# A change to a kernel

A Trainium2 kernel in raw Bass for eight cores. Each change is traced through the code before it is run; then its result is given, and at the end why.

## The inputs

From the reference program:

~~~python
D_MODEL = 1024
BATCH = 1
SEQ = 1024
DEPTH = 1
HEAD_DIM = 64
N_HEADS = D_MODEL // HEAD_DIM
N_HEADS_NSA = N_HEADS // 2
N_KV_NSA = 2
N_HEADS_SWA = N_HEADS - N_HEADS_NSA
N_KV_SWA = 2
MIX_WIDTH = N_HEADS * HEAD_DIM
CMP_BLOCK = 32
CMP_STRIDE = 16
CMP_HIDDEN = 4 * HEAD_DIM
SEL_BLOCK = 64
SEL_TOPN = 8
NSA_WINDOW = 512
SWA_WINDOW = 128
Q_BLOCK = 128
D_FF = 4 * D_MODEL
NORM_EPS = 1e-6
N_NSA_BRANCHES = 3
kernel_name = "hymba_nsa_swa_sink_alibi_sandwich_block"
_drawn_inputs = setup_inputs
def setup_inputs(seed: int = 0) -> dict:
    key = jax.random.key(seed)
    ks = jax.random.split(key, 16)
    n_cols = (N_HEADS_NSA * HEAD_DIM + 6 * N_KV_NSA * HEAD_DIM + N_HEADS_NSA * N_NSA_BRANCHES
              + N_HEADS_SWA * HEAD_DIM + 2 * N_KV_SWA * HEAD_DIM)
    f = jnp.float32
    nrm = lambda k, shape, s: jax.random.normal(k, shape, f) * s
    gain = lambda k: 1.0 + 0.05 * jax.random.normal(k, (DEPTH, D_MODEL), f)
    flat = CMP_BLOCK * HEAD_DIM
    return {
        "x": jax.random.normal(ks[0], (BATCH, SEQ, D_MODEL), f),
        "norm_mix_pre": gain(ks[1]),
        "w_in": nrm(ks[2], (DEPTH, D_MODEL, n_cols), D_MODEL ** -0.5),
        "cmp_pe_k": nrm(ks[3], (DEPTH, CMP_BLOCK, HEAD_DIM), 0.02),
        "cmp_w1_k": nrm(ks[4], (DEPTH, flat, CMP_HIDDEN), flat ** -0.5),
        "cmp_w2_k": nrm(ks[5], (DEPTH, CMP_HIDDEN, HEAD_DIM), CMP_HIDDEN ** -0.5),
        "cmp_pe_v": nrm(ks[6], (DEPTH, CMP_BLOCK, HEAD_DIM), 0.02),
        "cmp_w1_v": nrm(ks[7], (DEPTH, flat, CMP_HIDDEN), flat ** -0.5),
        "cmp_w2_v": nrm(ks[8], (DEPTH, CMP_HIDDEN, HEAD_DIM), CMP_HIDDEN ** -0.5),
        "sinks": nrm(ks[9], (DEPTH, N_KV_SWA, N_HEADS_SWA // N_KV_SWA), 0.5),
        "w_out": nrm(ks[10], (DEPTH, MIX_WIDTH, D_MODEL), MIX_WIDTH ** -0.5),
        "norm_mix_post": gain(ks[11]),
        "norm_mlp_pre": gain(ks[12]),
        "w_up": nrm(ks[13], (DEPTH, D_MODEL, D_FF), D_MODEL ** -0.5),
        "w_down": nrm(ks[14], (DEPTH, D_FF, D_MODEL), D_FF ** -0.5),
        "norm_mlp_post": gain(ks[15]),
    }
def setup_inputs(seed=0):
    import zlib
    import numpy as np
    out = dict(_drawn_inputs(seed))
    spreads = {}
    factors = {'cmp_pe_k': 47.694, 'cmp_pe_v': 6.3}
    for name, (base, spread) in spreads.items():
        noise = np.random.default_rng([zlib.crc32(name.encode()), seed]).standard_normal(out[name].shape)
        drawn = base * np.exp(spread * noise) if base else spread * noise
        out[name] = __import__('jax').numpy.asarray(drawn.astype(out[name].dtype))
    for name, factor in factors.items():
        out[name] = (out[name] * factor).astype(out[name].dtype)
    return out
~~~

## The kernel

This version passes the check below. Parts that the changes do not touch are left out, as marked.

~~~python
from contextlib import ExitStack
import numpy as np
import concourse.bass as bass
from concourse import mybir
F32 = mybir.dt.float32
F32R = mybir.dt.float32r
ALU = mybir.AluOpType
ACT = mybir.ActivationFunctionType
AX = mybir.AxisListType
P = 128
N_CORES = 8
D_MODEL = 1024
SEQ = 1024
KD = D_MODEL // P
NT = SEQ // P
OWN = NT - 1
HD = 64
GROUPS = 2
HPG = 4
N_HEADS = 16
N_CMP = 63
CMP_PAD = 64
N_SEL = 16
N_GATES = 24
D_FF = 4096
COLS = 512
EPS = 1e-6
NEG = -1e30
FORCED = 1e30
TAKEN = 2e30
NO_KEY = 1e25
KEY_TILES = {"sel": 8, "win": 5, "swa": 2}
KEY_AT = {"sel": 0, "win": 8, "swa": 13}
N_KEY_TILES = 15
HEADS = [("Kc", 0), ("Kw", 0), ("Ks", 0), ("Kc", 1), ("Kw", 1), ("Ks", 1)] + [(q, p) for q in ("Q1", "Q0") for p in range(4)] + [("Kl", 0), ("Kl", 1)]
PAIR = {item: m for m, item in enumerate(HEADS)}
PAIR_O = len(HEADS)
PAIR_MLP = PAIR_O + 8
MLP = ["U0", "U1"] + [s for j in range(6) for s in (f"U{j + 2}", f"D{j}")] + ["D6", "D7"]
N_PAIRS = PAIR_MLP + 4 * len(MLP)
RING = 8
PLACE = [2, 3, 4, 5, 6, 7, 2, 4, 0, 1, 5, 2, 4, 3, 0, 1] + [m % RING for m in range(PAIR_O, N_PAIRS)]
PLACE_BEFORE = [max([i for i in range(m) if PLACE[i] == PLACE[m]], default=None) for m in range(N_PAIRS)]
OUT_CHUNKS = [4, 5, 6, 7, 0, 1, 2, 3]
PROJECT = [(c, j) for js in (range(6), range(6, 8)) for c in range(2) for j in js]
RAW = ([("x", 0), ("w", 0), ("w", 1), ("w", 2), ("x", 1), ("x", 2), ("x", 3), ("w", 3), ("x", 4), ("w", 4), ("w", 5), ("x", 5), ("x", 6), ("x", 7)]
       + [("w", PAIR["Q1", p]) for p in range(4)] + [("w1", n) for n in range(4)] + [("w", PAIR["Q0", 0])]
       + [("w1", n) for n in range(4, 8)] + [("w", m) for m in range(PAIR["Q0", 1], N_PAIRS)])
FEW, MANY, BEGUN = 5, 12, 14
FIRST_W = 256
RAW_NO = {item: n for n, item in enumerate(RAW)}
RAW_GROW = RAW_NO["w", PAIR_MLP] + FEW
SPARE = {("w1", 4): 5, ("w1", 5): 6, ("w1", 6): 9, ("w1", 7): 10}
TURN = {n: i for i, n in enumerate(n for n in range(BEGUN, len(RAW)) if RAW[n] not in SPARE)}
RAW_CYCLE = [TURN[n] % FEW for n in range(RAW_GROW - FEW, RAW_GROW)] + list(range(FEW, MANY))
RAW_SLOT = [n if n < BEGUN else SPARE[item] if item in SPARE else TURN[n] % FEW if n < RAW_GROW else RAW_CYCLE[(n - RAW_GROW + FEW) % MANY]
            for n, item in enumerate(RAW)]
RAW_USE = [RAW_SLOT[:n + 1].count(RAW_SLOT[n]) for n in range(len(RAW))]
RAW_BEFORE = [max([i for i in range(n) if RAW_SLOT[i] == RAW_SLOT[n]], default=None) for n in range(len(RAW))]
C_IDENT = 0
C_TD = C_IDENT + P
C_TW = C_TD + SEQ
C_TS = C_TW + 640
C_TC = C_TS + 256
C_FORCE = C_TC + CMP_PAD
C_QS = C_FORCE + N_SEL
C_END = C_QS + N_HEADS
def slopes():
    s = (2.0 ** (-8.0 * (np.arange(N_HEADS) + 1) / N_HEADS)).astype(np.float32)
    return np.concatenate([s[0::2], s[1::2]])
# ... lines 71 to 75 left out
    def table(at, width, window):
        key = SEQ - width + np.arange(width)[None, :]
        dist = P * OWN + row - key
        c[:, at:at + width] = np.where((dist >= 0) & (dist < window) & (key >= first), -dist, NEG)
# ... lines 80 to 91 left out
FIRST = [("kv", c, half) for half in range(2) for c in range(2)]
FIRST += [("unit", (("Kw", t), ("Ks", t))) for t in (6, 7)] + [("unit", (("Kw", 4), ("Kw", 5)))]
FILLS = (FIRST + [("unit", (("Kw", 3),)), ("unit", (("Q1", OWN),)), ("key", (12, 13)), ("key", (14,)),
                  ("hidden", 0), ("gate",), ("turn_q", 8), ("turn_q", 12), ("turn_gate",), ("hidden", 1), ("key", (8, 9)), ("key", (10, 11)),
                  ("unit", (("Q0", OWN),)), ("compress",), ("turn_q", 0), ("turn_q", 4)])
SUMS_BANK = len(FIRST)
NF = len(FILLS)
FILL_OF = {part: n for n, f in enumerate(FILLS) if f[0] == "unit" for part in f[1]}
PIECES = [(t, p) for t in range(NT) for p in range(2)]
TURNED = [(t, t + 1) for t in range(0, NT, 2)]
def fill_no(*what):
    return FILLS.index(what)
DVE_ONLY = [*range(4), FILL_OF["Q0", OWN], FILL_OF["Q1", OWN], FILLS.index(("hidden", 0)), FILLS.index(("hidden", 1))]
ACT_ONLY = [FILLS.index(("gate",)), FILLS.index(("turn_gate",))]
def act_count(n):
    return sum(i not in DVE_ONLY for i in range(n + 1))
def drain_count(n):
    return sum(i not in ACT_ONLY for i in range(n + 1))
# ... lines 110 to 131 left out
USED = used_counts()
def layer(nc, xT, x_own, weights, w_gate, first_in, gains, w1, w2, pe_in, sinks, consts, out):
    SL = [float(s) for s in slopes()]
    ctx = ExitStack()
    with ctx:
# ... lines 137 to 146 left out
        def sb(name, shape, dt, at):
            return nc.alloc_sbuf_tensor_at(name, shape, dt, offset=at)
        def small(name, shape, dt=F32):
            at = spot[0]
            spot[0] = at + (4 * int(np.prod(shape[1:])) + 31) // 32 * 32
            return sb(name, shape, dt, at)
# ... lines 153 to 177 left out
        stat, std = small("stat", [P, 3]), small("std", [P, 3])
# ... lines 179 to 221 left out
        pt_lo = {which: sb(f"pt_lo{which[0]:d}{which[1]}", [P, COLS], F32R, at + (8192 if which[0] else 6144)) for which, at in parts_at.items()}
        gain = sb("gain", [P, 2, D_MODEL], F32, tile_at[0])
        gain_out = sb("gain_out", [P, D_MODEL], F32, tile_at[2] + 8192)
        x_res = sb("x_res", [P, D_MODEL], F32, z_at + 1024)
        h = sb("h", [P, D_MODEL], F32, tile_at[4])
        yg = sb("yg", [P, D_MODEL], F32, tile_at[4] + 4096)
        diag = sb("diag", [P, P], F32, z_at)
        m_hi = sb("m_hi", [P, KD, P], F32R, tile_at[4] + 8192)
        m_lo = sb("m_lo", [P, KD, P], F32R, tile_at[4] + 12288)
        r = [sb(f"r{n}", [P, COLS], F32, tile_at[6] + 2048 * n) for n in range(2)]
        u = [sb(f"u{n}", [P, COLS], F32, tile_at[6] + 4096 + 2048 * n) for n in range(2)]
        u_hi = [sb(f"u_hi{n}", [P, 4, P], F32R, tile_at[6] + 8192 + 2048 * n) for n in range(2)]
        u_lo = [sb(f"u_lo{n}", [P, 4, P], F32R, tile_at[6] + 12288 + 2048 * n) for n in range(2)]
        gg = sb("gg", [P, D_MODEL], F32, tile_at[2])
        xg = sb("xg", [P, D_MODEL], F32, tile_at[2] + 4096)
        junk = [sb(f"junk{n}", [P, COLS], F32, tile_at[1] + 2048 * n) for n in range(2)]
        y = sb("y", [P, D_MODEL], F32, tile_at[1] + 4096)
        psum = ctx.enter_context(nc.psum_tensor("psum", [P, 8 * COLS], F32))
        def bank(n, width=COLS):
            return psum[:, n * COLS:n * COLS + width]
        pt, ob = [bank(4), bank(5)], [bank(6), bank(7)]
        sums = bank(SUMS_BANK)
        pair_bank = [bank(2 + n % 2) for n in range(len(TURNED))]
        hidden_sums = [bank(FILLS.index(("hidden", kv)) % 8, 4 * (CMP_PAD + 2)).rearrange("p (h g n) -> p h g n", h=2, g=GROUPS)
                       for kv in range(2)]
        cmp_bank = bank(FILLS.index(("compress",)) % 8)
        kc_sum, vc_sum = cmp_bank[:, 0:2 * N_CMP], cmp_bank[0:N_CMP, 256:256 + P]
        def sem(name):
            return ctx.enter_context(nc.semaphore(name))
        s_raw = [sem(f"raw_loaded{n}") for n in range(BEGUN)]
        s_const, s_gw = sem("consts_loaded"), sem("gate_w_loaded")
        s_xh, s_xl, s_sq, s_sqa = sem("x_hi_ready"), sem("x_lo_ready"), sem("squares_ready"), sem("squares_added")
        s_wh, s_wl = sem("w_hi_ready"), sem("w_lo_ready")
        s_gh, s_gl = sem("gate_w_hi_ready"), sem("gate_w_lo_ready")
        s_set = sem("constants_set")
        s_x0h, s_x0l = sem("first_x_hi_ready"), sem("first_x_lo_ready")
        s_w0, s_w0h, s_w0l = sem("first_w_and_gain_loaded"), sem("first_w_hi_ready"), sem("first_w_lo_ready")
# ... lines 259 to 269 left out
        s_y, s_late, s_last_gain = sem("product_ready"), sem("gains_and_x_loaded"), sem("last_gain_loaded")
        s_pre = sem("gain_products_ready")
        s_ss, s_var, s_sd, s_rn = sem("row_squares"), sem("row_square_sum"), sem("row_std"), sem("row_rstd")
        s_yg, s_dg, s_yl = sem("y_gained"), sem("diagonal_ready"), sem("last_y_gained")
        s_h, s_yn = sem("h_ready"), sem("y_normed")
        s_mt, s_mh, s_ml = sem("m_turned"), sem("m_hi_ready"), sem("m_lo_ready")
        s_up, s_r, s_u = sem("up_ready"), sem("relu_ready"), sem("u_ready")
        s_ut, s_uh, s_ul = sem("u_turned"), sem("u_hi_ready"), sem("u_lo_ready")
        s_d, s_o, s_out = sem("down_ready"), sem("out_ready"), sem("out_stored")
        s_pc, s_za, s_vl = sem("piece_ready"), sem("a_taken_act"), sem("a_taken")
        s_tf, s_tfa, s_tfd = sem("tiles_turned"), sem("turned_taken_act"), sem("turned_taken")
        def lo_ready(m):
            return s_wl, m + 1
        USED_SEM = {"used": s_used, "product": s_y, "up": s_up, "fill": s_fill, "piece": s_pc}
        BLOCKS = [("swa", 0), ("swa", 1), ("win", 0), ("win", 1), ("cmp", 0), ("cmp", 1), ("sel", 0), ("sel", 1)]
        NB = len(BLOCKS)
        NO = {b: n for n, b in enumerate(BLOCKS)}
        width = lambda b: CMP_PAD if BLOCKS[b][0] == "cmp" else P * KEY_TILES[BLOCKS[b][0]]
        ITEMS, STEPS, ITEM_END, STEP_END, EXP_END, SCALED_END = [], [], [], [], [], []
# ... lines 289 to 298 left out
        CLOSES = [STEP_END[b] - 1 for b in range(NB) if BLOCKS[b][0] in ("swa", "sel")]
        CLOSE_NO = {t: n for n, t in enumerate(CLOSES)}
        OPENS = [min(t for t, (b, _) in enumerate(STEPS) if BLOCKS[b][1] == g and BLOCKS[b][0] != "swa") for g in range(GROUPS)]
        EARLY_STEPS = STEP_END[NO["sel", 0] - 1]
        WIN_STEPS, AFTER_WIN = STEP_END[NO["win", 0]], range(PAIR_O + 2, PAIR_O + 5)
        BANK, BANK_BEFORE = [], []
# ... lines 305 to 315 left out
        def before(where):
            return [max([i for i in range(t) if where[i] == where[t]], default=None) for t in range(len(where))]
        LAST_STEPS = STEP_END[NB - 2]
        TURN_BANK = [4 + t % 2 if t < LAST_STEPS else 2 + (t - LAST_STEPS) % 4 for t in range(len(STEPS))]
        PARTS = [(False, t % 3) if t < EARLY_STEPS else (True, t % 4) for t in range(len(STEPS))]
        TURN_BEFORE, PARTS_BEFORE = before(TURN_BANK), before(PARTS)
        def n_posts(b):
            return 11 if BLOCKS[b][0] == "cmp" else 2
        N_EARLY, N_AHEAD = 6, RING + 1
        EARLY = range(PAIR_O, PAIR_MLP + N_EARLY)
        def plan():
# ... lines 327 to 420 left out
            while left:
                best = None
                for e, ws in lists.items():
                    for rank, (w, xs) in enumerate(ws.items()):
# ... lines 425 to 428 left out
                        if any(d not in done for d in wanted):
                            continue
                        start = max([free[e]] + [done[d] + (2000 if "load" == d[0] else 210 if "PE" in (e, engine_of[d[0]]) else 140) for d in wanted])
                        if w == "scores" and BLOCKS[item_b[n]][0] != "swa":
                            start = max(start, 3000)
                        key = (start + later.get(w, 0), rank)
                        if best is None or key < best[0]:
                            best = (key, e, w, n, start)
                _, e, w, n, start = best
                free[e] = done[(w, n)] = start + cost(w, n)
                heads[w] += 1
                order[e].append((w, n))
                left -= 1
            return order
        ORDER = plan()
        ORDER["ACT"].insert(ORDER["ACT"].index(("hi", len(STEPS) - 1)) + 1, ("root_table", 0))
        ORDER["POOL"].insert(ORDER["POOL"].index(("scale", NB - 1)) + 1, ("gain_products", 0))
        N_OUTER = 4
        BEGIN = {("x", 0): COLS, ("w", 0): FIRST_W}
        PREPARE = []
        for item in RAW[:RAW_NO["x", OWN] + 1]:
            PREPARE.append(item)
            PREPARE += [("square", 0)] if item == ("w", 0) else [("square", item[1])] if item[0] == "x" and item[1] else []
        PREPARE += [("w", PAIR["Q1", p]) for p in range(4)]
        GELU_BEFORE = fill_no("key", (8, 9))
        CONVERT_BEFORE = {fill_no("hidden", 1): [PAIR["Q0", p] for p in range(4)], fill_no("key", (8, 9)): [PAIR["Kl", 0]],
                          fill_no("compress"): [PAIR["Kl", 1]]}
        LO_BEFORE = CONVERT_BEFORE
        block = ctx.enter_context(nc.Block())
        @block.sync
        def _(sp):
            def load(n):
                what, i = RAW[n]
                before = RAW_BEFORE[n]
                if n >= RAW_GROW and RAW_SLOT[n] >= FEW and before < RAW_GROW:
                    sp.wait_ge(s_S, len(ITEMS))
                if before is not None:
                    kind, j = RAW[before]
                    if kind == "x":
                        sp.wait_ge(s_xl, j + 1)
                        sp.wait_ge(s_sq, j + 1)
                    elif kind == "w":
                        sp.wait_ge(*lo_ready(j))
                    elif j % 4 < 3:
                        sp.wait_ge(s_hp, 3 * (j // 4) + j % 4 + 1)
                    else:
                        sp.wait_ge(s_fill, fill_no("hidden", j // 4) + 1)
                src = {"x": xT, "w": weights, "w1": w1}[what][i]
                at = FIRST_W if (what, i) == ("w", 0) else 0
                sp.dma_start(raw[RAW_SLOT[n]][:, at:], src[:, at:]).then_inc(s_raw[RAW_SLOT[n]], 16)
            sp.dma_start(raw[0][:], xT[0]).then_inc(s_raw[0], 16)
            for n in range(1, BEGUN):
                load(n)
            for dst, at, n in ((qtab, C_QS, N_HEADS), (ident, C_IDENT, P), (t_s, C_TS, 256), (t_c, C_TC, CMP_PAD), (force, C_FORCE, N_SEL),
                               (t_w, C_TW, 640)):
                sp.dma_start(dst[:], consts[:, at:at + n]).then_inc(s_const, 16)
            sp.dma_start(sink[:], sinks).then_inc(s_const, 16)
            sp.dma_start(pe_sb[:], pe_in).then_inc(s_const, 16)
            sp.dma_start(gw_raw[:], w_gate).then_inc(s_gw, 16)
            for n in range(BEGUN, RAW_NO["w1", 4]):
                load(n)
            sp.wait_ge(s_rstd, 1)
            for n in range(RAW_NO["w1", 4], RAW_NO["w1", 7] + 1):
                load(n)
            sp.wait_ge(s_fill, len(FIRST))
            sp.dma_start(w2_sb[:], w2).then_inc(s_w2, 16)
            for n in range(RAW_NO["w1", 7] + 1, RAW_NO["w", PAIR_O + FEW]):
                load(n)
            sp.wait_ge(s_pc, PIECES.index((1, 1)) + 1)
            sp.dma_start(t_d[:], consts[:, C_TD:C_TD + SEQ]).then_inc(s_td, 16)
            load(RAW_NO["w", PAIR_O + FEW])
            sp.wait_ge(s_tr, STEP_END[NO["win", 1]])
            sp.dma_start(x_res[:], x_own).then_inc(s_late, 16)
            sp.wait_ge(s_sc, len(ITEMS))
            sp.dma_start(gain[:], gains[:, 0:2, :]).then_inc(s_late, 16)
            for n in range(RAW_NO["w", PAIR_O + FEW] + 1, len(RAW)):
                load(n)
            sp.wait_ge(s_tr, STEP_END[NO["sel", 0]])
            sp.dma_start(gain_out[:], gains[:, 2, :]).then_inc(s_last_gain, 16)
            for c in range(2):
                sp.wait_ge(s_o, c + 1)
                sp.dma_start(out[:, c * COLS:(c + 1) * COLS], y[:, c * COLS:(c + 1) * COLS]).then_inc(s_out, 16)
            sp.wait_ge(s_out, 32)
        @block.tensor
        def _(pe):
            def three(dst, a_hi, a_lo, m, part, first, last, cols=COLS):
                hi, lo = (w[PLACE[m]][:].rearrange("p a c -> p (a c)")[:, part * cols:(part + 1) * cols] for w in (w_hi, w_lo))
                pe.matmul(dst, a_hi, hi, start=first, stop=False)
                pe.matmul(dst, a_lo, hi, start=False, stop=False)
                return pe.matmul(dst, a_hi, lo, start=False, stop=last)
            def turn_into(dst, z):
                return pe.transpose(dst, z.rearrange("p e d -> p (e d)"), ident[:])
            def kv_product(n, k, x_part, w, start=False, stop=False):
                _, c, half = FIRST[n]
                at = (k % 4) * 256 + c * P
                return pe.matmul(bank(n).rearrange("p (t q) -> p t q", q=P),
                                 w[PLACE[PAIR["Kc", k // 4]]][:].rearrange("p a c -> p (a c)")[:, at:at + P],
                                 x[:, 4 * half:4 * half + 4, x_part, k, :], start=start, stop=stop)
            def products(n, ks):
                for k in ks:
# ... lines 529 to 563 left out
            def turn_keys(dst, i, z):
                for g in range(GROUPS):
                    last = turn_into(dst[:, (2 * i + g) * P:(2 * i + g + 1) * P], z[:, g])
                return last
            def taken(n):
                if n in ACT_ONLY:
                    pe.wait_ge(s_act, act_count(n))
                else:
                    pe.wait_ge(s_drain, drain_count(n))
# ... lines 573 to 588 left out
            def compress():
                pe.wait_ge(s_w2, 16)
                pe.wait_ge(s_hid, 4)
                for hh in range(2):
                    pe.matmul(kc_sum, w2_sb[:, 0, hh, :], hid[0][:, hh].rearrange("p g n -> p (g n)"), start=(hh == 0), stop=(hh == 1))
                for g in range(GROUPS):
                    for hh in range(2):
                        last = pe.matmul(vc_sum[:, g * HD:(g + 1) * HD], hid[1][:, hh, g, :], w2_sb[:, 1, hh, 0:HD],
                                         start=(hh == 0), stop=(hh == 1))
                return last
# ... lines 599 to 645 left out
            def free(n):
                taken(max(i for i in range(NF) if i % 8 == n))
            def piece(n):
                t, p = PIECES[n]
                pe.wait_ge(*lo_ready(PAIR["Kl", p]))
                if p == 0 and t % 2 == 0:
                    if t >= 4:
                        pe.wait_ge(s_tfd, t // 2 - 1)
                    else:
                        free(2 + t // 2)
                for k in range(4 * p, 4 * p + 4):
                    last = three(pair_bank[t // 2][:, 256 * (t % 2):256 * (t % 2) + 256], x[:, t, 0, k, :], x[:, t, 1, k, :],
                                 PAIR["Kl", p], k % 4, k == 0 and t % 2 == 0, k == KD - 1 and t % 2 == 1, 256)
                last.then_inc(s_pc, 1)
            def turn_selected(n):
                pe.wait_ge(s_vl, n + 1)
                for i, t in enumerate(TURNED[n]):
                    last = turn_keys(pair_bank[n], i, z_l[t])
                last.then_inc(s_tf, 1)
# ... lines 665 to 710 left out
            def weigh(t):
# ... lines 712 to 718 left out
                if kind == "cmp":
                    last = pe.matmul(ob[g], vc[:, g, :], pct[:], start=t in OPENS, stop=False)
                else:
                    both = v[:, KEY_AT[kind] + kt, g].rearrange("p e d -> p (e d)")
                    pe.matmul(ob[g], both, pt_hi[PARTS[t]][:], start=(kind == "swa" and kt == 0) or t in OPENS, stop=False)
                    last = pe.matmul(ob[g], both, pt_lo[PARTS[t]][:], start=False, stop=t in CLOSES)
                last.then_inc(s_pv, 1)
            def project(n):
                c, j = PROJECT[n]
                m, k = PAIR_O + n // 2, OUT_CHUNKS[j]
                pe.wait_ge(*lo_ready(m))
                pe.wait_ge(s_sc, len(ITEMS))
                pe.wait_ge(s_oev, j // 2 + 1)
                last = three(bank(c), qa[:, 2 * k, :], qa[:, 2 * k + 1, :], m, n % 2, j == 0, j == KD - 1)
                if j == KD - 1:
                    last.then_inc(s_y, 1)
                elif n % 2:
                    last.then_inc(s_used, 1)
            for what, n in ORDER["PE"]:
                {"scores": scores, "turn": turn, "weigh": weigh, "project": project, "piece": piece, "turn_keys": turn_selected}[what](n)
            pe.wait_ge(s_pre, 2)
            for part, (src, diagonal) in enumerate(((xg, ident), (yg, diag))):
                for c in range(2):
                    if part:
                        pe.wait_ge(s_yg, c + 1)
                        pe.wait_ge(s_dg, 1)
                    for j in range(4):
                        last = pe.matmul(pt[c][:, j * P:(j + 1) * P], src[:, (4 * c + j) * P:(4 * c + j + 1) * P], diagonal[:],
                                         start=(part == 0 and j == 0), stop=(part == 1 and j == 3))
                    if part:
                        last.then_inc(s_mt, 1)
            def turn_u(j):
                pe.wait_ge(s_u, j + 1)
                if j >= 2:
                    pe.wait_ge(s_ul, j - 1)
                else:
                    pe.wait_ge(s_ml, j + 1)
                for f in range(4):
                    last = pe.transpose(pt[j % 2][:, f * P:(f + 1) * P], u[j % 2][:, f * P:(f + 1) * P], ident[:])
                last.then_inc(s_ut, 1)
            for n, name in enumerate(MLP):
                j = int(name[1:])
                m0 = PAIR_MLP + 4 * n
                if name[0] == "U":
                    if j >= 2:
                        pe.wait_ge(s_r, j - 1)
                    for k in range(KD):
                        if k % 2 == 0:
                            pe.wait_ge(*lo_ready(m0 + k // 2))
                        if j == 0 and k % 4 == 0:
                            pe.wait_ge(s_ml, k // 4 + 1)
                        last = three(bank(2 + j % 2), m_hi[:, k, :], m_lo[:, k, :], m0 + k // 2, k % 2, k == 0, k == KD - 1)
                        if k in (1, 3, 5):
                            last.then_inc(s_used, 1)
                    last.then_inc(s_up, 1)
                    if j:
                        turn_u(j - 1)
                else:
                    pe.wait_ge(s_ul, j + 1)
                    if j < 7:
                        for f in range(4):
                            pe.wait_ge(*lo_ready(m0 + f))
                            for c in range(2):
                                last = three(ob[c], u_hi[j % 2][:, f, :], u_lo[j % 2][:, f, :], m0 + f, c, j == 0 and f == 0, False)
                            last.then_inc(s_used, 1)
                            if j == 6 and f == 1:
                                turn_u(7)
                    else:
                        for c in range(2):
                            for f in range(4):
                                pe.wait_ge(*lo_ready(m0 + f))
                                last = three(ob[c], u_hi[j % 2][:, f, :], u_lo[j % 2][:, f, :], m0 + f, c, False, f == 3)
                            last.then_inc(s_d, 1)
        @block.scalar
        def _(act):
            copy = lambda dst, src, **kw: act.activation(dst, src, ACT.Copy, **kw)
            def convert(m):
                n = RAW_NO["w", m]
                act.wait_ge(s_raw[RAW_SLOT[n]], 16 * RAW_USE[n])
                if PLACE_BEFORE[m] is not None:
                    kind, count = USED[PLACE_BEFORE[m]]
                    act.wait_ge(USED_SEM[kind], count)
                if m in AFTER_WIN:
                    act.wait_ge(s_tr, WIN_STEPS)
                elif PAIR_O + 2 <= m < PAIR_MLP:
                    act.wait_ge(s_pv, EARLY_STEPS)
                at = BEGIN.get(("w", m), 0)
                copy(w_hi[PLACE[m]][:].rearrange("p a c -> p (a c)")[:, at:], raw[RAW_SLOT[n]][:, at:]).then_inc(s_wh, 1)
            act.dma_start(first_w[:], first_in).then_inc(s_w0, 16)
            act.wait_ge(s_set, 1)
# ... lines 809 to 811 left out
            act.wait_ge(s_raw[0], 16)
            copy(x[:, 0:4, 0, 0, :], tiles(raw[0][:, 0:BEGIN["x", 0]]), scale=gain_k[:, 0:1]).then_inc(s_x0h, 1)
            copy(w_hi[PLACE[0]][:, 0, 0:FIRST_W], first_w[:, 0:FIRST_W]).then_inc(s_w0h, 1)
            for what, i in PREPARE:
                if what == "w":
# ... lines 817 to 819 left out
                if what == "x":
                    act.wait_ge(s_raw[slot], 16 * RAW_USE[RAW_NO["x", i]])
                    at = BEGIN.get((what, i), 0)
                    copy(x[:, at // P:, 0, i, :], tiles(raw[slot][:, at:]), scale=gain_k[:, i:i + 1]).then_inc(s_xh, 1)
                else:
                    if i >= 3:
                        act.wait_ge(s_sqa, i - 2)
                    act.activation(sq[i % 2][:] if i else sq_sum[:], raw[slot][:], ACT.Square).then_inc(s_sq, 1)
            act.wait_ge(s_gw, 16)
            copy(gw_hi[:], gw_raw[:]).then_inc(s_gh, 1)
            for half in range(2):
                act.wait_ge(s_sum, half + 1)
                act.activation(std_all[:, half * COLS:(half + 1) * COLS], sums, ACT.Sqrt, bias=eps[:], scale=1.0 / D_MODEL).then_inc(s_std, 1)
            act.wait_ge(s_rstd, 1)
            twice = lambda ap: ap.rearrange("p (a d) -> p a d", d=HD).unsqueeze(2).to_broadcast([P, ap.shape[1] // HD, 2, HD])
            values = lambda ap: ap.rearrange("p (g d) -> p g d", d=HD)
            def keys_hi(tiles, src):
                return copy(k_hi[:, tiles[0]:tiles[0] + len(tiles)].rearrange("p t g k -> p (t g k)"), src[:, 0:256 * len(tiles)])
            def gelu():
                act.wait_ge(s_drain, drain_count(fill_no("hidden", 1)))
                for kv in range(2):
                    for hh in range(2):
                        part = hid[kv][:, hh]
                        act.activation(part, part, ACT.Gelu_apprx_tanh, bias=bias[:, kv, hh:hh + 1]).then_inc(s_hid, 1)
            for n, what in enumerate(FILLS):
                for m in CONVERT_BEFORE.get(n, []):
# ... lines 846 to 852 left out
                if what[0] == "compress":
                    copy(kc_hi[:, :, 0:N_CMP], kc_sum.rearrange("p (g n) -> p g n", g=2)).then_inc(s_act, 1)
                elif what[0] == "unit":
                    for i, (name, t) in enumerate(what[1]):
# ... lines 857 to 863 left out
                elif what[0] == "gate":
                    copy(turned_gate[:], src[0:N_GATES, 0:P]).then_inc(s_act, 1)
                elif what[0] == "turn_gate":
                    act.activation(gate[:], src[:, 0:N_GATES], ACT.Sigmoid, scale=rstd[:, OWN:OWN + 1]).then_inc(s_act, 1)
                else:
                    copy(qa[:, what[1]:what[1] + 4, :].rearrange("p h q -> p (h q)"), src).then_inc(s_act, 1)
            def a_hi(n):
                act.wait_ge(s_pc, PIECES.index((TURNED[n][1], 1)) + 1)
                for i, t in enumerate(TURNED[n]):
                    src, by = pair_bank[n][:, 256 * i:256 * i + 256], rstd[:, t:t + 1]
                    copy(z_l[t][:], twice(src[:, 0:P]), scale=by)
                    last = copy(v[:, t, :, 0, :], values(src[:, P:2 * P]), scale=by)
                last.then_inc(s_za, 1)
            def selected_hi(n):
                act.wait_ge(s_tf, n + 1)
                keys_hi(TURNED[n], pair_bank[n]).then_inc(s_tfa, 1)
            def exp_item(n):
                b, head = ITEMS[n]
                kind, g = BLOCKS[b]
                act.wait_ge(s_sc, n + 1)
                for j in (range(HPG) if head is None else [head]):
                    p = probc[g][:, j * CMP_PAD:(j + 1) * CMP_PAD] if head is None else prob[kind, g][j][:]
                    act.activation(p, p, ACT.Exp, bias=nmax[:, b, j:j + 1], scale=-1.0,
                                   accum_out=den[:, b, j:j + 1]).then_inc(s_exp, 1)
                if kind == "swa" and head == HPG - 1:
                    act.wait_ge(s_ns, g + 1)
                    act.activation(esink[:, b, :], esink[:, b, :], ACT.Exp).then_inc(s_exp, 1)
            def turned_hi(t):
                b, kt = STEPS[t]
                act.wait_ge(s_tr, t + 1)
                if PARTS_BEFORE[t] is not None:
                    act.wait_ge(s_pv, PARTS_BEFORE[t] + 1)
                if BLOCKS[b][0] == "cmp":
                    if BLOCKS[b][1]:
                        act.wait_ge(s_pv, STEP_END[NO["cmp", 0]])
                    copy(pct[:, 0:256], bank(TURN_BANK[t])[0:CMP_PAD, 0:256]).then_inc(s_hi, 1)
                else:
                    copy(pt_hi[PARTS[t]][:], bank(TURN_BANK[t])).then_inc(s_hi, 1)
            def mixed_copy(t):
                kind, g = BLOCKS[STEPS[t][0]]
                act.wait_ge(s_pv, t + 1)
                if CLOSE_NO[t]:
                    act.wait_ge(s_oev, CLOSE_NO[t])
                src = ob[g][0:HD, :].rearrange("p (c e q) -> p e c q", c=2, e=2)
                for e in range(2):
                    last = copy(mixed[e * HD:(e + 1) * HD], src[:, e])
                last.then_inc(s_oa, 1)
            def mixed_hi(t):
                kind, g = BLOCKS[STEPS[t][0]]
                act.wait_ge(s_om, CLOSE_NO[t] + 1)
                h0 = (8 if kind == "swa" else 0) + g * HPG
                copy(qa[:, h0:h0 + HPG:2, :], mixed[:]).then_inc(s_oh, 1)
            def root_table(_):
                act.activation(std[:, 0:1], rstd[:, 0:1], ACT.Sqrt)
            for what, n in ORDER["ACT"]:
                {"root_table": root_table, "exp": exp_item, "hi": turned_hi, "out_copy": mixed_copy, "out_hi": mixed_hi, "a_hi": a_hi, "keys_hi": selected_hi, "w_hi": convert}[what](n)
            def row_squares(n, src):
                if n >= 2:
                    act.wait_ge(s_ss, n - 1)
                act.activation(junk[n % 2][:], src, ACT.Square, accum_out=ss[:, n:n + 1]).then_inc(s_ss, 1)
            def root(n):
                act.wait_ge(s_ss, 2 * n + 2)
                act.wait_ge(s_var, n + 1)
                act.activation(std[:, n:n + 1], ss[:, 2 * n + 1:2 * n + 2], ACT.Sqrt, bias=stat[:, n:n + 1], scale=1.0 / D_MODEL).then_inc(s_sd, 1)
            for c in range(2):
                act.wait_ge(s_y, c + 1)
                row_squares(c, bank(c))
            root(0)
            for c in range(2):
                act.wait_ge(s_mt, c + 1)
                copy(m_hi[:, 4 * c:4 * c + 4, :].rearrange("p k q -> p (k q)"), pt[c]).then_inc(s_mh, 1)
            for m in range(PAIR_MLP + N_EARLY, PAIR_MLP + N_AHEAD):
                convert(m)
            for c in range(2):
                act.wait_ge(s_h, c + 1)
                row_squares(2 + c, h[:, c * COLS:(c + 1) * COLS])
            root(1)
            act.wait_ge(s_rn, 2)
            def turned_u_hi(j):
                act.wait_ge(s_ut, j + 1)
                if j >= 2:
                    act.wait_ge(*[(USED_SEM[k], c) for k, c in [USED[PAIR_MLP + 4 * MLP.index(f"D{j - 2}") + 3]]][0])
                copy(u_hi[j % 2][:].rearrange("p f q -> p (f q)"), pt[j % 2]).then_inc(s_uh, 1)
            for n, name in enumerate(MLP):
                j = int(name[1:])
                m = PAIR_MLP + 4 * n + RING
                for p in range(4):
                    if p == 2 and name == "D6":
                        turned_u_hi(7)
                    if p == (0 if name == "U0" else 3) and name[0] == "U":
                        act.wait_ge(s_up, j + 1)
                        if j >= 2:
                            act.wait_ge(s_u, j - 1)
                        act.activation(r[j % 2][:], bank(2 + j % 2), ACT.Relu, scale=stat[:, 1:2]).then_inc(s_r, 1)
                        if j:
                            turned_u_hi(j - 1)
                    if PAIR_MLP + N_AHEAD <= m + p < N_PAIRS:
                        convert(m + p)
            for c in range(2):
                act.wait_ge(s_d, c + 1)
                row_squares(4 + c, ob[c])
            root(2)
        @block.vector
        def _(dve):
            TT, STT, TS = dve.tensor_tensor, dve.scalar_tensor_tensor, dve.tensor_scalar
            f32 = lambda ap: ap.bitcast(F32)
            chain = [0]
            def link(ins):
                ins.then_inc(s_dc, 1)
                chain[0] += 1
                dve.wait_ge(s_dc, chain[0])
            def convert(m):
                at = BEGIN.get(("w", m), 0)
                dve.wait_ge(s_wh, m + 1)
                TT(w_lo[PLACE[m]][:].rearrange("p a c -> p (a c)")[:, at:], raw[RAW_SLOT[RAW_NO["w", m]]][:, at:],
                   f32(w_hi[PLACE[m]][:]).rearrange("p a c -> p (a c)")[:, at:], ALU.subtract).then_inc(s_wl, 1)
            dve.memset(eps[:], EPS)
            dve.memset(ones[:], 1.0)
# ... lines 982 to 986 left out
            def x_lo(i, first, end):
                own = slice(first // P, end // P)
                return STT(x[:, own, 1, i, :], tiles(raw[RAW_SLOT[RAW_NO["x", i]]][:, first:end]), gain_k[:, i:i + 1], f32(x[:, own, 0, i, :]),
                           ALU.mult, ALU.subtract)
# ... lines 991 to 993 left out
            first = slice(0, FIRST_W)
            TT(w_lo[PLACE[0]][:, 0, first], first_w[:, first], f32(w_hi[PLACE[0]][:, 0, first]), ALU.subtract).then_inc(s_w0l, 1)
            for what, i in PREPARE:
                if what == "w":
# ... lines 998 to 1001 left out
                elif i:
                    dve.wait_ge(s_sq, i + 1)
                    if i >= 2:
                        dve.wait_ge(s_sqa, i - 1)
                    TT(sq_sum[:], sq_sum[:], sq[i % 2][:], ALU.add).then_inc(s_sqa, 1)
            dve.wait_ge(s_gh, 1)
            TT(gw_lo[:], gw_raw[:], f32(gw_hi[:]), ALU.subtract).then_inc(s_gl, 1)
            dve.wait_ge(s_const, 16 * 8)
            link(TS(nsink[:], sink[:], -1.0, None, ALU.mult))
            def kv_rows(n):
                _, c, half = FIRST[n]
                dve.wait_ge(s_fill, n + 1)
                tokens = lambda ap: ap.rearrange("p (n q e) -> p e q n", n=32, e=2)
                for g in range(GROUPS):
                    rows = slice(g * HD, (g + 1) * HD)
                    for e in range(2):
                        last = TT(zkv[e * HD:(e + 1) * HD, :, 2 * c + g, 1 + 32 * half:33 + 32 * half], tokens(bank(n)[rows, :])[:, e],
                                  tokens(rstd_all[rows, half * COLS:(half + 1) * COLS])[:, e], ALU.mult)
                last.then_inc(s_drain, 1)
            def all_factors(half):
                cols = slice(half * COLS, (half + 1) * COLS)
                dve.wait_ge(s_std, half + 1)
                dve.reciprocal(rstd_all[:, cols], std_all[:, cols]).then_inc(s_rall, 1)
                dve.wait_ge(s_rall, half + 1)
            all_factors(0)
            kv_rows(0)
# ... lines 1028 to 1037 left out
            def values_lo(t, tile, src):
                return STT(v[:, tile, :, 1, :], values(src), rstd[:, t:t + 1], f32(v[:, tile, :, 0, :]), ALU.mult, ALU.subtract)
            def keys_lo(tiles, src):
                flat = lambda ap: ap[:, tiles[0]:tiles[0] + len(tiles)].rearrange("p t g k -> p (t g k)")
                return TT(flat(k_lo), src[:, 0:256 * len(tiles)], f32(flat(k_hi)), ALU.subtract)
            for n, what in enumerate(FILLS):
# ... lines 1044 to 1046 left out
                if what[0] == "hidden":
                    kv = what[1]
                    dve.wait_ge(s_fill, n + 1)
                    dve.tensor_copy(hid[kv][:], hidden_sums[kv][:, :, :, 1:1 + N_CMP])
                    dve.tensor_reduce(bias[:, kv, :], hidden_sums[kv][:, :, 0, 0:CMP_PAD + 1:CMP_PAD], AX.X, ALU.add).then_inc(s_drain, 1)
                    continue
                if n in (FILL_OF["Q0", OWN], FILL_OF["Q1", OWN]):
                    dve.wait_ge(s_fill, n + 1)
                    i = int(what[1][0][0][1])
                    TT(z_q[i][:], src.rearrange("p (h d) -> p h d", d=HD).unsqueeze(2).to_broadcast([P, 8, 2, HD]),
                       rq[:, 8 * i:8 * i + 8].unsqueeze(2).unsqueeze(3).to_broadcast([P, 8, 2, HD]), ALU.mult).then_inc(s_drain, 1)
                    continue
                if n < 2 or n in ACT_ONLY:
# ... lines 1060 to 1076 left out
            def a_lo(n):
                dve.wait_ge(s_za, n + 1)
                for i, t in enumerate(TURNED[n]):
                    last = values_lo(t, t, pair_bank[n][:, 256 * i + P:256 * i + 2 * P])
                last.then_inc(s_vl, 1)
            def selected_lo(n):
                dve.wait_ge(s_tfa, n + 1)
                keys_lo(TURNED[n], pair_bank[n]).then_inc(s_tfd, 1)
            def score_item(n):
# ... lines 1086 to 1102 left out
                if kind == "swa" and head == HPG - 1:
                    dve.wait_ge(s_sc, n + 1)
                    TT(esink[:, b, :], nmax[:, b, :], sink[:, g * HPG:(g + 1) * HPG], ALU.add).then_inc(s_ns, 1)
            def post(x):
                b, k = x
# ... lines 1108 to 1151 left out
            def turned_lo(t):
                b, kt = STEPS[t]
                dve.wait_ge(s_hi, t + 1)
                if BLOCKS[b][0] == "cmp":
                    dve.tensor_copy(pct[:, 256:COLS], bank(TURN_BANK[t])[0:CMP_PAD, 256:COLS]).then_inc(s_lo, 1)
                else:
                    TT(pt_lo[PARTS[t]][:], bank(TURN_BANK[t]), f32(pt_hi[PARTS[t]][:]), ALU.subtract).then_inc(s_lo, 1)
            def mixed_add(t):
                g = BLOCKS[STEPS[t][0]][1]
                src = ob[g][HD:P, :].rearrange("p (c e q) -> p e c q", c=2, e=2)
                dve.wait_ge(s_oa, CLOSE_NO[t] + 1)
                for e in range(2):
                    rows = slice(e * HD, (e + 1) * HD)
                    last = TT(mixed[rows], src[:, e], mixed[rows], ALU.add)
                last.then_inc(s_om, 1)
            for what, n in ORDER["DVE"]:
                {"take": score_item, "post": post, "lo": turned_lo, "out_mix": mixed_add,
                 "a_lo": a_lo, "keys_lo": selected_lo, "w_lo": convert}[what](n)
            def first_half(n):
                dve.wait_ge(s_ss, 2 * n + 1)
                TS(stat[:, n:n + 1], ss[:, 2 * n:2 * n + 1], 1.0 / D_MODEL, EPS, ALU.mult, ALU.add).then_inc(s_var, 1)
            def row_rstd(n):
                dve.wait_ge(s_sd, n + 1)
                dve.reciprocal(stat[:, n:n + 1], std[:, n:n + 1]).then_inc(s_rn, 1)
                dve.wait_ge(s_rn, n + 1)
            half = [slice(0, COLS), slice(COLS, D_MODEL)]
            dve.wait_ge(s_pre, 2)
            for c in range(2):
                dve.wait_ge(s_ss, c + 1)
                if c == 0:
                    first_half(0)
                TT(yg[:, half[c]], bank(c), gg[:, half[c]], ALU.mult).then_inc(s_yg, 1)
            row_rstd(0)
            TS(diag[:], ident[:], stat[:, 0:1], None, ALU.mult).then_inc(s_dg, 1)
            for c in range(2):
                dve.wait_ge(s_mh, c + 1)
                TT(m_lo[:, 4 * c:4 * c + 4, :].rearrange("p k q -> p (k q)"), pt[c],
                   f32(m_hi[:, 4 * c:4 * c + 4, :]).rearrange("p k q -> p (k q)"), ALU.subtract).then_inc(s_ml, 1)
            for c in range(2):
                STT(y[:, half[c]], bank(c), stat[:, 0:1], gain[:, 0, half[c]], ALU.mult, ALU.mult).then_inc(s_yn, 1)
            for m in range(PAIR_MLP + N_EARLY, PAIR_MLP + N_AHEAD):
                convert(m)
            first_half(1)
            row_rstd(1)
            def turned_u_lo(j):
                dve.wait_ge(s_uh, j + 1)
                TT(u_lo[j % 2][:].rearrange("p f q -> p (f q)"), pt[j % 2], f32(u_hi[j % 2][:]).rearrange("p f q -> p (f q)"),
                   ALU.subtract).then_inc(s_ul, 1)
            for n, name in enumerate(MLP):
                j = int(name[1:])
                m = PAIR_MLP + 4 * n + RING
                for p in range(4):
                    if name[0] == "U" and j and p == 3:
                        turned_u_lo(j - 1)
                    if p == 2 and name == "D6":
                        turned_u_lo(7)
                    if PAIR_MLP + N_AHEAD <= m + p < N_PAIRS:
                        convert(m + p)
            dve.wait_ge(s_last_gain, 16)
            for c in range(2):
                dve.wait_ge(s_ss, 5 + c)
                if c == 0:
                    first_half(2)
                TT(y[:, half[c]], ob[c], gain_out[:, half[c]], ALU.mult).then_inc(s_yl, 1)
            row_rstd(2)
            dve.wait_ge(s_yl, 2)
            for c in range(2):
                STT(y[:, half[c]], y[:, half[c]], stat[:, 2:3], h[:, half[c]], ALU.mult, ALU.add).then_inc(s_o, 1)
        @block.gpsimd
        def _(pool):
            pool.wait_ge(s_const, 16 * 8)
            pool.wait_ge(s_sqa, KD - 1)
            for kv in range(2):
                for late in range(2):
                    pool.tensor_copy(zkv[:, :, 2 * kv:2 * kv + 2, (CMP_PAD + 1) * late],
                                     pe_sb[:, kv, 8 * late:8 * late + 8].unsqueeze(2).to_broadcast([P, 8, GROUPS])).then_inc(s_emb, 1)
            def scale(b):
                kind, g = BLOCKS[b]
                pool.wait_ge(s_post, b + 1)
                if kind == "cmp":
                    pool.wait_ge(s_td, 16)
                    pool.tensor_tensor(wmask[g][:].rearrange("p (j t) -> p j t", t=HD), t_d[:].rearrange("p (j t) -> p j t", t=HD),
                                       selmask[:, g, :].unsqueeze(2).to_broadcast([P, N_SEL, HD]), ALU.add).then_inc(s_wm, 1)
                else:
                    for j in range(HPG):
                        pr = prob[kind, g][j][:]
                        last = pool.tensor_scalar(pr, pr, rgate[:, b, j:j + 1], 0.0, ALU.mult, ALU.add)
                    last.then_inc(s_p, 1)
            def mixed_lo(t):
                kind, g = BLOCKS[STEPS[t][0]]
                pool.wait_ge(s_oh, CLOSE_NO[t] + 1)
                h0 = (8 if kind == "swa" else 0) + g * HPG
                pool.tensor_tensor(qa[:, h0 + 1:h0 + HPG:2, :], mixed[:], qa[:, h0:h0 + HPG:2, :].bitcast(F32),
                                   ALU.subtract).then_inc(s_oev, 1)
            def gain_products(_):
                pool.wait_ge(s_late, 32)
                pool.wait_ge(s_tr, STEP_END[NO["sel", 0]])
                pool.tensor_tensor(xg[:], x_res[:], gain[:, 1, :], ALU.mult).then_inc(s_pre, 1)
                pool.tensor_tensor(gg[:], gain[:, 0, :], gain[:, 1, :], ALU.mult).then_inc(s_pre, 1)
            for what, n in ORDER["POOL"]:
                {"scale": scale, "out_lo": mixed_lo, "gain_products": gain_products}[what](n)
            for c in range(2):
                cols = slice(c * COLS, (c + 1) * COLS)
                pool.wait_ge(s_yn, c + 1)
                pool.tensor_tensor(h[:, cols], y[:, cols], x_res[:, cols], ALU.add).then_inc(s_h, 1)
            for name in MLP:
                j = int(name[1:])
                if name[0] == "U":
                    pool.wait_ge(s_r, j + 1)
                    if j >= 2:
                        pool.wait_ge(s_ut, j - 1)
                    pool.tensor_tensor(u[j % 2][:], r[j % 2][:], r[j % 2][:], ALU.mult).then_inc(s_u, 1)
def kernel(**inputs):
    import concourse.bacc as bacc
    from concourse.bass_utils import run_bass_kernel_spmd
    def of(name):
        return np.asarray(inputs[name])[0]
    def chunks(w):
        k = w.shape[0] // P
        return w.reshape(k // 2, 2, P, COLS).transpose(0, 2, 1, 3).reshape(k // 2, P, 2 * COLS)
# ... lines 1272 to 1274 left out
    cols = lambda at, n=P: w[:, at:at + n]
    join = lambda *a: np.concatenate(a, axis=1)
    def quads(w):
        return w.reshape(2, 4, P, 256).transpose(0, 2, 1, 3).reshape(2, P, 2 * COLS)
# ... lines 1279 to 1303 left out
    for core in range(N_CORES):
# ... lines 1305 to 1308 left out
    aps = [nc.dram_tensor(n, a.shape, F32, kind="ExternalInput").ap() for n, a in maps[0].items()]
    out = nc.dram_tensor("out", (P, D_MODEL), F32, kind="ExternalOutput").ap()
# ... lines 1311 to 1314 left out
~~~

## The check

Each version is built for the chip and then run in the instruction-level simulator with its race detector on. The run must end, and the outputs must be finite and agree with the reference within bounds. A version can fail by a data race, a semaphore race, a deadlock, NaN or inf, wrong values, a read of memory that it has not written, or a refusal by the build. The simulator fills memory that was never written with NaN and refuses most reads of bytes that still belong to an earlier tile.

## Change 1, to the kernel above

~~~diff
--- before.py
+++ after.py
@@ -240,6 +240,7 @@
         def bank(n, width=COLS):
             return psum[:, n * COLS:n * COLS + width]
         pt, ob = [bank(4), bank(5)], [bank(6), bank(7)]
+        m_bank = [bank(4 + q, 2 * P) for q in range(4)]
         sums = bank(SUMS_BANK)
         pair_bank = [bank(2 + n % 2) for n in range(len(TURNED))]
         hidden_sums = [bank(FILLS.index(("hidden", kv)) % 8, 4 * (CMP_PAD + 2)).rearrange("p (h g n) -> p h g n", h=2, g=GROUPS)
@@ -444,6 +445,7 @@
         ORDER["ACT"].insert(ORDER["ACT"].index(("hi", len(STEPS) - 1)) + 1, ("root_table", 0))
         ORDER["POOL"].insert(ORDER["POOL"].index(("scale", NB - 1)) + 1, ("gain_products", 0))
         N_OUTER = 4
+        STORED = [slice(0, COLS), slice(COLS, COLS + 256), slice(COLS + 256, D_MODEL)]
         BEGIN = {("x", 0): COLS, ("w", 0): FIRST_W}
         PREPARE = []
         for item in RAW[:RAW_NO["x", OWN] + 1]:
@@ -505,10 +507,10 @@
                 load(n)
             sp.wait_ge(s_tr, STEP_END[NO["sel", 0]])
             sp.dma_start(gain_out[:], gains[:, 2, :]).then_inc(s_last_gain, 16)
-            for c in range(2):
-                sp.wait_ge(s_o, c + 1)
-                sp.dma_start(out[:, c * COLS:(c + 1) * COLS], y[:, c * COLS:(c + 1) * COLS]).then_inc(s_out, 16)
-            sp.wait_ge(s_out, 32)
+            for n, cols in enumerate(STORED):
+                sp.wait_ge(s_o, n + 1)
+                sp.dma_start(out[:, cols], y[:, cols]).then_inc(s_out, 16)
+            sp.wait_ge(s_out, 16 * len(STORED))
         @block.tensor
         def _(pe):
             def three(dst, a_hi, a_lo, m, part, first, last, cols=COLS):
@@ -738,21 +740,19 @@
                 {"scores": scores, "turn": turn, "weigh": weigh, "project": project, "piece": piece, "turn_keys": turn_selected}[what](n)
             pe.wait_ge(s_pre, 2)
             for part, (src, diagonal) in enumerate(((xg, ident), (yg, diag))):
-                for c in range(2):
+                for q in range(4):
                     if part:
-                        pe.wait_ge(s_yg, c + 1)
+                        pe.wait_ge(s_yg, q // 2 + 1)
                         pe.wait_ge(s_dg, 1)
-                    for j in range(4):
-                        last = pe.matmul(pt[c][:, j * P:(j + 1) * P], src[:, (4 * c + j) * P:(4 * c + j + 1) * P], diagonal[:],
-                                         start=(part == 0 and j == 0), stop=(part == 1 and j == 3))
+                    for j in range(2):
+                        last = pe.matmul(m_bank[q][:, j * P:(j + 1) * P], src[:, (2 * q + j) * P:(2 * q + j + 1) * P], diagonal[:],
+                                         start=(part == 0 and j == 0), stop=(part == 1 and j == 1))
                     if part:
                         last.then_inc(s_mt, 1)
             def turn_u(j):
                 pe.wait_ge(s_u, j + 1)
                 if j >= 2:
                     pe.wait_ge(s_ul, j - 1)
-                else:
-                    pe.wait_ge(s_ml, j + 1)
                 for f in range(4):
                     last = pe.transpose(pt[j % 2][:, f * P:(f + 1) * P], u[j % 2][:, f * P:(f + 1) * P], ident[:])
                 last.then_inc(s_ut, 1)
@@ -765,8 +765,8 @@
                     for k in range(KD):
                         if k % 2 == 0:
                             pe.wait_ge(*lo_ready(m0 + k // 2))
-                        if j == 0 and k % 4 == 0:
-                            pe.wait_ge(s_ml, k // 4 + 1)
+                        if j == 0 and k % 2 == 0:
+                            pe.wait_ge(s_ml, k // 2 + 1)
                         last = three(bank(2 + j % 2), m_hi[:, k, :], m_lo[:, k, :], m0 + k // 2, k % 2, k == 0, k == KD - 1)
                         if k in (1, 3, 5):
                             last.then_inc(s_used, 1)
@@ -929,9 +929,9 @@
                 act.wait_ge(s_y, c + 1)
                 row_squares(c, bank(c))
             root(0)
-            for c in range(2):
-                act.wait_ge(s_mt, c + 1)
-                copy(m_hi[:, 4 * c:4 * c + 4, :].rearrange("p k q -> p (k q)"), pt[c]).then_inc(s_mh, 1)
+            for q in range(4):
+                act.wait_ge(s_mt, q + 1)
+                copy(m_hi[:, 2 * q:2 * q + 2, :].rearrange("p k q -> p (k q)"), m_bank[q]).then_inc(s_mh, 1)
             for m in range(PAIR_MLP + N_EARLY, PAIR_MLP + N_AHEAD):
                 convert(m)
             for c in range(2):
@@ -1177,16 +1177,16 @@
             half = [slice(0, COLS), slice(COLS, D_MODEL)]
             dve.wait_ge(s_pre, 2)
             for c in range(2):
-                dve.wait_ge(s_ss, c + 1)
+                dve.wait_ge(s_y, c + 1)
+                TT(yg[:, half[c]], bank(c), gg[:, half[c]], ALU.mult).then_inc(s_yg, 1)
                 if c == 0:
                     first_half(0)
-                TT(yg[:, half[c]], bank(c), gg[:, half[c]], ALU.mult).then_inc(s_yg, 1)
             row_rstd(0)
             TS(diag[:], ident[:], stat[:, 0:1], None, ALU.mult).then_inc(s_dg, 1)
-            for c in range(2):
-                dve.wait_ge(s_mh, c + 1)
-                TT(m_lo[:, 4 * c:4 * c + 4, :].rearrange("p k q -> p (k q)"), pt[c],
-                   f32(m_hi[:, 4 * c:4 * c + 4, :]).rearrange("p k q -> p (k q)"), ALU.subtract).then_inc(s_ml, 1)
+            for q in range(4):
+                dve.wait_ge(s_mh, q + 1)
+                TT(m_lo[:, 2 * q:2 * q + 2, :].rearrange("p k q -> p (k q)"), m_bank[q],
+                   f32(m_hi[:, 2 * q:2 * q + 2, :]).rearrange("p k q -> p (k q)"), ALU.subtract).then_inc(s_ml, 1)
             for c in range(2):
                 STT(y[:, half[c]], bank(c), stat[:, 0:1], gain[:, 0, half[c]], ALU.mult, ALU.mult).then_inc(s_yn, 1)
             for m in range(PAIR_MLP + N_EARLY, PAIR_MLP + N_AHEAD):
@@ -1209,14 +1209,14 @@
                         convert(m + p)
             dve.wait_ge(s_last_gain, 16)
             for c in range(2):
-                dve.wait_ge(s_ss, 5 + c)
+                dve.wait_ge(s_d, c + 1)
+                TT(y[:, half[c]], ob[c], gain_out[:, half[c]], ALU.mult).then_inc(s_yl, 1)
                 if c == 0:
                     first_half(2)
-                TT(y[:, half[c]], ob[c], gain_out[:, half[c]], ALU.mult).then_inc(s_yl, 1)
             row_rstd(2)
             dve.wait_ge(s_yl, 2)
-            for c in range(2):
-                STT(y[:, half[c]], y[:, half[c]], stat[:, 2:3], h[:, half[c]], ALU.mult, ALU.add).then_inc(s_o, 1)
+            for cols in STORED:
+                STT(y[:, cols], y[:, cols], stat[:, 2:3], h[:, cols], ALU.mult, ALU.add).then_inc(s_o, 1)
         @block.gpsimd
         def _(pool):
             pool.wait_ge(s_const, 16 * 8)
~~~

### Trace

1. Hunks in order.
 - `m_bank = [bank(4 + q, 2 * P) for q in range(4)]`: names 256 columns of PSUM banks 4, 5, 6, 7. Banks 4 and 5 are `pt`; 6 and 7 are `ob`.
 - `STORED`: three column slices, 0:512, 512:768, 768:1024.
 - Sync tail: three stores, waits on `s_o` 1, 2, 3, and `s_out` 48.
 - PE: the turn of m goes from two groups of four blocks to four groups of two; `s_mt` goes to 4; `turn_u` loses its `s_ml` wait; U0 waits `s_ml` per two k.
 - ACT: four copies into `m_hi`, `s_mh` to 4.
 - DVE: `yg` waits `s_y` in place of `s_ss`; four `m_lo`, `s_ml` to 4.
 - DVE tail: the gained product waits `s_d` in place of `s_ss`; the final STT runs over `STORED`.

2. Stores. DVE increments `s_o` three times, in slice order. The sync engine waits 1, stores 0:512; waits 2, stores 512:768; waits 3, stores 768:1024. The slices are disjoint and cover 1024 columns. The total on `s_out` is 3 * 16 = 48, which `16 * len(STORED)` demands, so no intermediate value is relied on. Each STT reads its own `y` columns in place, after `dve.wait_ge(s_yl, 2)` covers both TTs, and reads `stat[:, 2:3]` after the `s_rn` wait in `row_rstd(2)`. This part holds.

3. Are banks 6 and 7 free when PE starts `m_bank[2]` and `m_bank[3]`? Part 0 waits only `s_pre` 2 itself. PE has already run every `project`, and for j = 7 that includes `pe.wait_ge(s_oev, j // 2 + 1)` = 4. `CLOSES` has four entries (two swa, two sel). The fourth `s_oev` comes from POOL after `s_oh` 4, which follows `s_om` 4, which follows the DVE read of `ob` and, through `s_oa`, the ACT read. Both readers are finished. Banks 4 and 5 were written by turns whose readers precede the last weigh, whose result that same close drains. The exact waits inside `weigh` are left out, but `hi` and `lo` of a step feed its matmuls. Nothing new is exposed there.

4. Accumulation flags. Bank 4: part 0, j = 0 has start and clears the whole bank's bits; j = 1 finds clear bits and overwrites columns 128:256; part 1, j = 0 and 1 add. The same goes for q = 1, 2, 3 in their own banks, so no start falls between a bank's part 0 and part 1. Source columns are (2q + j) * 128: q = 0 gives 0 and 128; q = 3 gives 768 and 896. For part 1, q = 0, 1 need `yg` columns 0:512, with `s_yg` 1; q = 2, 3 need the rest, with `s_yg` 2. This is right.

5. Readers of the turned m. `s_mt` rises once per q in part 1. At q = 0, ACT waits 1 and copies bank 4 to `m_hi[:, 0:2]`; PE is then writing bank 5. DVE waits `s_mh` 1 and reads bank 4 after ACT is done with it; ACT may be on bank 5. At q = 3 ACT reads bank 7 into `m_hi[:, 6:8]`, and DVE follows. No two engines are in one bank here. Both sides have 256 elements.

6. U0: k = 0 waits `s_ml` 1, k = 2 waits 2, k = 4 waits 3, k = 6 waits 4. Chunk k lies in part k // 2, so each is ready. Does the removed wait of `turn_u(0)` leave bank 4 open? `turn_u(0)` runs after U1's matmuls, and U0's k = 6 already waited `s_ml` 4 on the same PE stream. `turn_u(1)` and D0's writes to `ob` come later still. All four banks are read out by then. The removed wait was redundant.

7. DVE and `yg`. Before, `dve.wait_ge(s_ss, c + 1)` meant that ACT had finished `row_squares(c, bank(c))`. Now both engines wait for the same count:
 - ACT: `act.wait_ge(s_y, c + 1)` then `row_squares(c, bank(c))`, an activation reading bank c.
 - DVE: `dve.wait_ge(s_y, c + 1)` then `TT(yg[:, half[c]], bank(c), gg[:, half[c]], ALU.mult)`.
 Is some other edge left? `s_pre` 2 comes from POOL and says nothing about ACT's squares. `first_half(0)`, with its wait `s_ss` 1, now stands after the c = 0 TT. Thus for c = 0 neither read is ordered with the other. Both take 128 partitions and all 512 columns of bank 0, so all four quadrants coincide. For c = 1, DVE knows only `s_ss` 1; ACT's read of bank 1 produces `s_ss` 2, which DVE does not wait for. Again there is no edge.

8. Does it matter, both being reads? The Trainium skill's page on PSUM says that two engines on one bank and quadrant at once raise a collision, ScalarE read against VectorE read included, and that the colliding readers mostly receive wrong data. The chip does not stall either one. Under the check's wording a PSUM bank conflict counts as a data race. If both engines are idle when PE fires `s_y` 1, both start on bank 0 together, and 512 elements each overlap for nearly the whole read.

9. The tail repeats it. ACT: `act.wait_ge(s_d, c + 1)` then `row_squares(4 + c, ob[c])`. DVE: `dve.wait_ge(s_d, c + 1)` then `TT(y[:, half[c]], ob[c], ...)`. `dve.wait_ge(s_last_gain, 16)` concerns an old load. The `s_ss` 5 wait is again after the c = 0 TT. Bank 6 is read by both with nothing between, then bank 7 likewise.

10. Do the moved waits open anything in SBUF? The write to `y` follows POOL's read of `y` for h: `s_h` 2, ACT's `s_ss` 4, `root(1)`, `s_sd` 2, DVE's `row_rstd(1)`. It is ordered. `yg` overlies an earlier tile region; `s_y` carries `s_oev` 4 and hence the last attention work. `junk` ends where `y` starts, 4096 bytes in. `stat` and `ss` keep their `s_ss`, `s_var` and `s_sd` edges. There is no cycle either: `root(0)` waits `s_var` 1, DVE reaches `first_half(0)` after one TT, and that needs only `s_pre` 2, `s_y` 1 and `s_ss` 1. The TT has one PSUM input and one SBUF input, which is legal.

11. Weighing. The store split, the four turned groups and the dropped `s_ml` wait all hold. What remains is the unordered pair of ACT and DVE reads of banks 0 and 1, and later of 6 and 7, first met at `s_y` 1. The values would be right if the simulator overlooked read against read; whether its detector counts such a pair is the main doubt. By the printed waits and the chip's rule, the forecast is a PSUM bank conflict.

Verdict before the run: it fails with a data race (chance of passing: 36 in 100).

### Result

The version failed with a data race.

~~~text
PsumBankConflict: PSUM bank conflict (core 0): Activation READ(psum) and the earlier DVE READ(psum) both use PSUM bank 0, partitions 0-31, and nothing orders them: the earlier instruction is DVE instruction #266 and engine Activation is only synchronized with DVE instructions through #261.
Prior Instruction I-3458 : DVE TensorTensor wait:S[product_ready]>=1 out=[dt.float32@yg_191_set:[[1024, 128], [1, 512]]] in=[dt.float32@psum_set:[[4096, 128], [1, 512]], dt.float32@gg_203_set:[[1024, 128], [1, 512]]] op=AluOpType.mult  update:S[y_gained]++1
Current Instruction I-2781 : ACT Activation wait:S[product_ready]>=1 out=[dt.float32@junk0_205_set:[[512, 128], [1, 512]], dt.float32@ss_78_set:[[6, 128], [1, 1]]] in=[dt.float32@psum_set:[[4096, 128], [1, 512]], 0, 1, 0] func=ActivationFunctionType.Square  update:S[row_squares]++1
~~~

## Trying a fix

Step 7 found this pair: ACT's Square I-2781 and DVE's TensorTensor I-3458 (#266) wait only for `product_ready` 1; ACT knows DVE through #261. Bank 1 and step 9's banks 6 and 7 repeat it. Restoring both `s_ss` waits orders each DVE read without new increments.

~~~diff
--- before.py
+++ after.py
@@ -1178,5 +1178,5 @@
             dve.wait_ge(s_pre, 2)
             for c in range(2):
-                dve.wait_ge(s_y, c + 1)
+                dve.wait_ge(s_ss, c + 1)
                 TT(yg[:, half[c]], bank(c), gg[:, half[c]], ALU.mult).then_inc(s_yg, 1)
                 if c == 0:
@@ -1210,5 +1210,5 @@
             dve.wait_ge(s_last_gain, 16)
             for c in range(2):
-                dve.wait_ge(s_d, c + 1)
+                dve.wait_ge(s_ss, 5 + c)
                 TT(y[:, half[c]], ob[c], gain_out[:, half[c]], ALU.mult).then_inc(s_yl, 1)
                 if c == 0:
~~~

ACT raises `s_ss` 1, 2, 5 and 6 as its squares of banks 0, 1, 6 and 7 finish, and each square waited for the product, so PE, ACT and DVE follow in turn. No cycle arises: `root` needs `s_var`, which follows a TT that, of the squares, needs only the first. The four `m_bank` groups and three stores keep their counts. The remaining risk is a second fault in those parts, hidden by the early stop; the printed waits show none. Chance of passing: 93 in 100.

The patched version passed the check.

The pass confirms that the two `s_ss` waits suffice for all four banks, 0, 1, 6 and 7, and that the check finds no second fault behind the first; it tests neither wait alone, and the patched version was not run on a chip. The patch cures the fault. It gives up the early start of the `yg` and `y` products beside ACT's squares, and keeps the place of each loop's c = 0 product before `first_half`, the four turned groups and the three stores.

## Why change 1 failed

The deciding rule, from the message and the Trainium skill's page on PSUM, is that two engines on one bank and quadrant need an order between them, reads included. Before the change, `dve.wait_ge(s_ss, c + 1)` and `dve.wait_ge(s_ss, 5 + c)` gave it, since `s_ss` rises when ACT's read completes. On a chip, overlapping ScalarE and VectorE reads raise a collision error and mostly return wrong data, by that page's measurements.

The trace in hindsight. Step 7 decided it, and step 9 applied the same reasoning to banks 6 and 7. The result settles the doubt of step 11 whether the detector counts read against read.

Step 8 credits the check's wording with counting a PSUM bank conflict as a data race; the printed check does not name such a conflict, and it is the result that classes it so. Step 3 rests partly on the left-out lines of `weigh`, as it says.

The failing run reported bank 0 alone. In the patched version each of the four DVE reads waits directly for the ACT read of its own bank, and that version passed.

To carry over. When a wait on another reader's completion is replaced by a wait on the producer, check whether ACT and DVE can then read one PSUM bank and quadrant together, because two reads there need an order as well.
